# Layer-norm statistics shared between the scalar and vector engines, with modulation waits hoisted and the start-up constant loads delayed

A Trainium2 kernel in raw Bass, reviewed for correctness before it was run.

## The reference

~~~python
import math
import jax, jax.numpy as jnp
from jax import lax
import numpy as np
D_MODEL = 1024
BATCH = 1
SEQ = 256
DEPTH = 2
MIX_WIDTH = D_MODEL
ATT_WIDTH = MIX_WIDTH // 2
FOURIER_WIDTH = MIX_WIDTH - ATT_WIDTH
N_HEADS = 8
HEAD_DIM = ATT_WIDTH // (2 * N_HEADS)
V_HEAD_DIM = 2 * HEAD_DIM
N_FGROUPS = 4
FGROUP_DIM = FOURIER_WIDTH // N_FGROUPS
IN_COLS = 3 * ATT_WIDTH + FOURIER_WIDTH
D_FF = ((8 * D_MODEL + 3 * 256 - 1) // (3 * 256)) * 256
Q_BLOCK = 128
LN_EPS = 1e-5
SUBLN_EPS = 1e-5
ALPHA = (2.0 * DEPTH) ** 0.25
BETA = (8.0 * DEPTH) ** -0.25
LAMBDA_STD = 0.1
def layer_norm(x, g, b):
    x32 = x.astype(jnp.float32)
    mu = jnp.mean(x32, axis=-1, keepdims=True)
    var = jnp.mean(jnp.square(x32 - mu), axis=-1, keepdims=True)
    return ((x32 - mu) * lax.rsqrt(var + LN_EPS) * g + b).astype(x.dtype)
def lambda_init_fn(layer_idx):
    return 0.8 - 0.6 * math.exp(-0.3 * layer_idx)
def diff_attention(q, k, v, lam, lam_init, subln_g):
    B, S = q.shape[0], q.shape[1]
    nb = S // Q_BLOCK
    slopes = jnp.exp2(-8.0 * jnp.arange(1, N_HEADS + 1, dtype=jnp.float32) / N_HEADS)
    kpos = jnp.arange(S, dtype=jnp.float32)
    scale = HEAD_DIM ** -0.5
    qb = q.reshape(B, nb, Q_BLOCK, N_HEADS, 2, HEAD_DIM).transpose(1, 0, 2, 3, 4, 5)
    starts = jnp.arange(nb, dtype=jnp.float32) * Q_BLOCK
    def block(args):
        qi, start = args
        s = jnp.einsum('bqhcd,bkhcd->bhcqk', qi, k).astype(jnp.float32) * scale
        qpos = start + jnp.arange(Q_BLOCK, dtype=jnp.float32)
        dist = jnp.abs(qpos[:, None] - kpos[None, :])
        s = s - slopes[:, None, None, None] * dist[None, None]
        p = jax.nn.softmax(s, axis=-1)
        a = p[:, :, 0] - lam * p[:, :, 1]
        o = jnp.einsum('bhqk,bkhd->bqhd', a.astype(v.dtype), v).astype(jnp.float32)
        o = o * lax.rsqrt(jnp.mean(jnp.square(o), axis=-1, keepdims=True) + SUBLN_EPS)
        o = o * subln_g * (1.0 - lam_init)
        return o.astype(v.dtype)
    out = lax.map(block, (qb, starts))
    return out.transpose(1, 0, 2, 3, 4).reshape(B, S, N_HEADS * V_HEAD_DIM)
def fourier_mix(u, w_f, b_f):
    B, S = u.shape[0], u.shape[1]
    ug = u.reshape(B, S, N_FGROUPS, FGROUP_DIM).astype(jnp.float32)
    f = jnp.fft.fft(ug, axis=3, norm='ortho')
    f = jnp.fft.fft(f, axis=1, norm='ortho').real.astype(u.dtype)
    y = jnp.einsum('bsgc,gcd->bsgd', f, w_f)
    return y.reshape(B, S, FOURIER_WIDTH) + b_f
def swiglu(h, w_gu, w_down):
    gu = jnp.einsum('bsd,df->bsf', h, w_gu)
    g, up = gu[..., :D_FF], gu[..., D_FF:]
    return jnp.einsum('bsf,fd->bsd', jax.nn.silu(g) * up, w_down)
def first_inputs(seed: int = 0) -> dict:
    key = jax.random.key(seed)
    ks = jax.random.split(key, 16)
    f32 = jnp.float32
    nrm = lambda k, shape: jax.random.normal(k, shape, f32)
    return {
        'x': nrm(ks[0], (BATCH, SEQ, D_MODEL)),
        'ln_in_g': 1.0 + 0.01 * nrm(ks[1], (D_MODEL,)),
        'ln_in_b': 0.01 * nrm(ks[2], (D_MODEL,)),
        'w_in': nrm(ks[3], (DEPTH, D_MODEL, IN_COLS)) * D_MODEL ** -0.5,
        'lam_params': LAMBDA_STD * nrm(ks[4], (DEPTH, 4, HEAD_DIM)),
        'subln_g': 1.0 + 0.01 * nrm(ks[5], (DEPTH, V_HEAD_DIM)),
        'w_f': nrm(ks[6], (DEPTH, N_FGROUPS, FGROUP_DIM, FGROUP_DIM)) * FGROUP_DIM ** -0.5,
        'b_f': 0.01 * nrm(ks[7], (DEPTH, FOURIER_WIDTH)),
        'w_o': nrm(ks[8], (DEPTH, MIX_WIDTH, D_MODEL)) * (MIX_WIDTH ** -0.5 * BETA),
        'ln1_g': 1.0 + 0.01 * nrm(ks[9], (DEPTH, D_MODEL)),
        'ln1_b': 0.01 * nrm(ks[10], (DEPTH, D_MODEL)),
        'w_gu': nrm(ks[11], (DEPTH, D_MODEL, 2 * D_FF)) * D_MODEL ** -0.5,
        'w_down': nrm(ks[12], (DEPTH, D_FF, D_MODEL)) * (D_FF ** -0.5 * BETA),
        'ln2_g': 1.0 + 0.01 * nrm(ks[13], (DEPTH, D_MODEL)),
        'ln2_b': 0.01 * nrm(ks[14], (DEPTH, D_MODEL)),
    }
def first_block(x, ln_in_g, ln_in_b, w_in, lam_params, subln_g, w_f, b_f, w_o,
              ln1_g, ln1_b, w_gu, w_down, ln2_g, ln2_b):
    B, S = x.shape[0], x.shape[1]
    h = layer_norm(x, ln_in_g, ln_in_b)
    for l in range(DEPTH):
        lam_init = lambda_init_fn(l)
        proj = jnp.einsum('bsd,de->bse', h, w_in[l])
        q = proj[..., :ATT_WIDTH].reshape(B, S, N_HEADS, 2, HEAD_DIM)
        k = proj[..., ATT_WIDTH:2 * ATT_WIDTH].reshape(B, S, N_HEADS, 2, HEAD_DIM)
        v = proj[..., 2 * ATT_WIDTH:3 * ATT_WIDTH].reshape(B, S, N_HEADS, V_HEAD_DIM)
        u = proj[..., 3 * ATT_WIDTH:]
        lp = lam_params[l].astype(jnp.float32)
        lam = jnp.exp(jnp.sum(lp[0] * lp[1])) - jnp.exp(jnp.sum(lp[2] * lp[3])) + lam_init
        a = diff_attention(q, k, v, lam, lam_init, subln_g[l])
        f = fourier_mix(u, w_f[l], b_f[l])
        mix = jnp.einsum('bse,ed->bsd', jnp.concatenate([a, f], axis=-1), w_o[l])
        h = layer_norm(ALPHA * h + mix, ln1_g[l], ln1_b[l])
        h = layer_norm(ALPHA * h + swiglu(h, w_gu[l], w_down[l]), ln2_g[l], ln2_b[l])
    return h
DEPTH_2 = 1
N_ATTN_HEADS = 8
HEAD_DIM_2 = 64
ATTN_WIDTH = N_ATTN_HEADS * HEAD_DIM_2
N_CONV_GROUPS = 8
CONV_GROUP_DIM = 64
CONV_WIDTH = N_CONV_GROUPS * CONV_GROUP_DIM
CONV_KSIZE = 3
D_FF_2 = 2816
N_SUBLAYERS = 3
N_MOD = 3
EPS = 1e-6
FFN_RES_WEIGHT = 0.5
MIX_IN_WIDTH = 3 * CONV_WIDTH + 3 * ATTN_WIDTH + 2 * D_MODEL
def rmsnorm(x, g):
    xf = x.astype(jnp.float32)
    inv = lax.rsqrt(jnp.mean(xf * xf, axis=-1, keepdims=True) + EPS)
    return (xf * inv).astype(x.dtype) * g
def modulate(x, shift, scale):
    return x * (1 + scale[:, None, :]) + shift[:, None, :]
def swiglu_2(x, w_gu, w_down):
    g, u = jnp.split(x @ w_gu, 2, axis=-1)
    return (jax.nn.silu(g) * u) @ w_down
def short_conv(b_gate, c_gate, xin, conv_w):
    v = c_gate * xin
    S = v.shape[1]
    vp = jnp.pad(v, ((0, 0), (CONV_KSIZE - 1, 0), (0, 0)))
    y = conv_w[0] * vp[:, 0:S, :]
    for k in range(1, CONV_KSIZE):
        y = y + conv_w[k] * vp[:, k:k + S, :]
    return b_gate * y
def stick_breaking_attention(q, k, v):
    S = q.shape[2]
    scale = HEAD_DIM_2 ** -0.5
    qf = q.astype(jnp.float32)
    kf = k.astype(jnp.float32)
    vf = v.astype(jnp.float32)
    outs = []
    for i in range(S // Q_BLOCK):
        start = i * Q_BLOCK
        end = start + Q_BLOCK
        q_blk = qf[:, :, start:end, :]
        k_c = kf[:, :, :end, :]
        v_c = vf[:, :, :end, :]
        z = jnp.einsum('bhqd,bhkd->bhqk', q_blk, k_c) * scale
        t_pos = start + jnp.arange(Q_BLOCK)
        s_pos = jnp.arange(end)
        valid = s_pos[None, :] < t_pos[:, None]
        sp = jnp.where(valid, jax.nn.softplus(z), 0.0)
        rem = lax.cumsum(sp, axis=3, reverse=True) - sp
        log_a = jax.nn.log_sigmoid(z) - rem
        a = jnp.where(valid, jnp.exp(log_a), 0.0)
        outs.append(jnp.einsum('bhqk,bhkd->bhqd', a, v_c))
    return jnp.concatenate(outs, axis=2).astype(q.dtype)
def mixer(u, w_mix_in, b_merge, conv_w, w_conv_out, w_attn_out, w_out):
    B, S, _ = u.shape
    proj = u @ w_mix_in
    idx = [CONV_WIDTH, 2 * CONV_WIDTH, 3 * CONV_WIDTH,
           3 * CONV_WIDTH + ATTN_WIDTH, 3 * CONV_WIDTH + 2 * ATTN_WIDTH,
           3 * CONV_WIDTH + 3 * ATTN_WIDTH, 3 * CONV_WIDTH + 3 * ATTN_WIDTH + D_MODEL]
    cb, cc, cx, q, k, v, ga, gb = jnp.split(proj, idx, axis=-1)
    ya = short_conv(cb, cc, cx, conv_w) @ w_conv_out
    def heads(t):
        return t.reshape(B, S, N_ATTN_HEADS, HEAD_DIM_2).transpose(0, 2, 1, 3)
    o = stick_breaking_attention(heads(q), heads(k), heads(v))
    o = o.transpose(0, 2, 1, 3).reshape(B, S, ATTN_WIDTH)
    yb = o @ w_attn_out
    merged = jax.nn.sigmoid(ga + b_merge[0]) * ya + jax.nn.sigmoid(gb + b_merge[1]) * yb
    return merged @ w_out
def second_inputs(seed: int = 0) -> dict:
    key = jax.random.key(seed)
    ks = jax.random.split(key, 24)
    f32 = jnp.float32
    L, D = DEPTH_2, D_MODEL
    def nrm(k, shape, s):
        return jax.random.normal(k, shape, f32) * s
    return {
        "x": nrm(ks[0], (BATCH, SEQ, D), 1.0),
        "c": nrm(ks[1], (BATCH, D), 1.0),
        "w_ada": nrm(ks[2], (L, D, N_SUBLAYERS * N_MOD * D), 0.5 * D ** -0.5),
        "b_ada": nrm(ks[3], (L, N_SUBLAYERS * N_MOD * D), 0.02),
        "norm1_g": 1.0 + nrm(ks[4], (L, D), 0.02),
        "ffn1_w_gu": nrm(ks[5], (L, D, 2 * D_FF_2), D ** -0.5),
        "ffn1_w_down": nrm(ks[6], (L, D_FF_2, D), D_FF_2 ** -0.5),
        "norm2_g": 1.0 + nrm(ks[7], (L, D), 0.02),
        "w_mix_in": nrm(ks[8], (L, D, MIX_IN_WIDTH), D ** -0.5),
        "b_merge": nrm(ks[9], (L, 2, D), 0.02),
        "conv_w": nrm(ks[10], (L, CONV_KSIZE, CONV_WIDTH), CONV_KSIZE ** -0.5),
        "w_conv_out": nrm(ks[11], (L, CONV_WIDTH, D), CONV_WIDTH ** -0.5),
        "w_attn_out": nrm(ks[12], (L, ATTN_WIDTH, D), ATTN_WIDTH ** -0.5),
        "w_out": nrm(ks[13], (L, D, D), D ** -0.5),
        "norm3_g": 1.0 + nrm(ks[14], (L, D), 0.02),
        "ffn2_w_gu": nrm(ks[15], (L, D, 2 * D_FF_2), D ** -0.5),
        "ffn2_w_down": nrm(ks[16], (L, D_FF_2, D), D_FF_2 ** -0.5),
        "final_g": 1.0 + nrm(ks[17], (D,), 0.02),
    }
def second_block(x, c, w_ada, b_ada, norm1_g, ffn1_w_gu, ffn1_w_down, norm2_g,
              w_mix_in, b_merge, conv_w, w_conv_out, w_attn_out, w_out,
              norm3_g, ffn2_w_gu, ffn2_w_down, final_g):
    B = x.shape[0]
    c_act = jax.nn.silu(c)
    h = x
    for l in range(DEPTH_2):
        mod = (c_act @ w_ada[l] + b_ada[l]).reshape(B, N_SUBLAYERS, N_MOD, D_MODEL)
        u = modulate(rmsnorm(h, norm1_g[l]), mod[:, 0, 0], mod[:, 0, 1])
        h = h + FFN_RES_WEIGHT * mod[:, 0, 2][:, None, :] * swiglu_2(u, ffn1_w_gu[l], ffn1_w_down[l])
        u = modulate(rmsnorm(h, norm2_g[l]), mod[:, 1, 0], mod[:, 1, 1])
        y = mixer(u, w_mix_in[l], b_merge[l], conv_w[l], w_conv_out[l], w_attn_out[l], w_out[l])
        h = h + mod[:, 1, 2][:, None, :] * y
        u = modulate(rmsnorm(h, norm3_g[l]), mod[:, 2, 0], mod[:, 2, 1])
        h = h + FFN_RES_WEIGHT * mod[:, 2, 2][:, None, :] * swiglu_2(u, ffn2_w_gu[l], ffn2_w_down[l])
    return rmsnorm(h, final_g)
def setup_inputs(seed=0):
    out = dict(first_inputs(seed))
    for name, value in second_inputs(seed + 1).items():
        if name != "x":
            out[name + "_2"] = value
    return out
def reference(
    x, ln_in_g, ln_in_b, w_in, lam_params, subln_g, w_f, b_f, w_o, ln1_g, ln1_b, w_gu, w_down,
    ln2_g, ln2_b, c_2, w_ada_2, b_ada_2, norm1_g_2, ffn1_w_gu_2, ffn1_w_down_2, norm2_g_2,
    w_mix_in_2, b_merge_2, conv_w_2, w_conv_out_2, w_attn_out_2, w_out_2, norm3_g_2,
    ffn2_w_gu_2, ffn2_w_down_2, final_g_2,
):
    x = first_block(
        x, ln_in_g, ln_in_b, w_in, lam_params, subln_g, w_f, b_f, w_o, ln1_g, ln1_b, w_gu,
        w_down, ln2_g, ln2_b,
    )
    return second_block(
        x, c_2, w_ada_2, b_ada_2, norm1_g_2, ffn1_w_gu_2, ffn1_w_down_2, norm2_g_2, w_mix_in_2,
        b_merge_2, conv_w_2, w_conv_out_2, w_attn_out_2, w_out_2, norm3_g_2, ffn2_w_gu_2,
        ffn2_w_down_2, final_g_2,
    )
_drawn_inputs = setup_inputs
def setup_inputs(seed=0):
    import zlib
    import numpy as np
    out = dict(_drawn_inputs(seed))
    spreads = {}
    factors = {'ln_in_g': 4.515,
     'ln_in_b': 3.253,
     'lam_params': 4.548,
     'subln_g': 8.0,
     'b_f': 8.0,
     'ln1_g': 3.511,
     'ln1_b': 3.409,
     'ln2_g': 3.604,
     'ln2_b': 3.498,
     'norm1_g_2': 8.0,
     'norm2_g_2': 7.262,
     'b_merge_2': 8.0,
     'norm3_g_2': 64.0,
     'final_g_2': 7.961,
     'w_attn_out_2': 3.144}
    for name, (base, spread) in spreads.items():
        noise = np.random.default_rng([zlib.crc32(name.encode()), seed]).standard_normal(out[name].shape)
        drawn = base * np.exp(spread * noise) if base else spread * noise
        out[name] = __import__('jax').numpy.asarray(drawn.astype(out[name].dtype))
    for name, factor in factors.items():
        out[name] = (out[name] * factor).astype(out[name].dtype)
    return out
~~~

## The kernel before

This version passed the check below.

Parts that the change does not touch are left out, as marked.

~~~python
import math
from contextlib import ExitStack
import numpy as np
import concourse.bass as bass
from concourse import mybir
F32 = mybir.dt.float32
F32R = mybir.dt.float32r
BF16 = mybir.dt.bfloat16
ALU = mybir.AluOpType
ACT = mybir.ActivationFunctionType
AX_X = mybir.AxisListType.X
P = 128
S = 256
D = 1024
KT = D // P
DEPTH = 2
HEADS = 8
ATT = 512
HD = 32
VD = 64
GROUPS = 4
FF = 2816
FT = FF // (2 * P)
SLOTS = 3
CH = 2048
LAYER_CHUNKS = 8 + 4 + 3 * FT
MIX_CHUNKS = 20 + 2 + 2 + 4
N_CHUNKS = DEPTH * LAYER_CHUNKS + 2 * 3 * FT + MIX_CHUNKS
ADA_COLS = 384
ADA_TILES = 9 * D // ADA_COLS
ADA_STEPS = FT - 3
MODS = 3 * KT
ALPHA = (2.0 * DEPTH) ** 0.25
LN_EPS = 1e-5
SUBLN_EPS = 1e-5
RMS_EPS = 1e-6
LN1_G, LN1_B, LN2_G, LN2_B, B_F, SUBLN, ONE_MINUS_LI, LAM_INIT, LAM_ROWS = 0, 8, 16, 24, 32, 36, 37, 38, 39
LAYER_COLS = LAM_ROWS + 4 * HD
LNI_G, LNI_B, C_COL, B_ADA, NORM_G, B_MERGE, CONV_W, FINAL_G = 0, 8, 16, 24, 96, 120, 136, 148
COMMON_COLS = FINAL_G + 8
IDENT, ONES_D, TRI, ONES, MASK, DFT_S, DFT_C = 0, 128, 256, 384, 512, 896, 1920
CONST_COLS = DFT_C + 256
DIST, SLOPES = 0, 512
CONST16_COLS = SLOPES + HEADS * P
V0, V1, Q0, K0, Q1, K1, U0, U1, O0, G0 = 0, 1, 2, 3, 4, 5, 6, 7, 8, 12
def fused_blocks(nc, xT, stream, ada, w_f, layer_params, common_params, consts32, consts16, outT):
    with ExitStack() as ctx:
        def sb(name, shape, dt=F32):
            return ctx.enter_context(nc.sbuf_tensor(name, shape, dt))
        def sem(name):
            return ctx.enter_context(nc.semaphore(name))
# ... lines 52 to 67 left out
        gates = sb("gates", [P, 3, KT])
        mean = sb("mean", [P, S])
        var = sb("var", [P, S])
        rstd = sb("rstd", [P, S])
        small = sb("small", [P, 128])
        partial = sb("partial", [P, 2, S])
# ... lines 74 to 128 left out
        B = [ctx.enter_context(nc.psum_tensor(f"bank{i}", [P, 512], F32)) for i in range(8)]
        STATS = B[7]
        RES = [B[4], B[5], B[2], B[3]]
        raw_landed = [sem(f"raw_landed{i}") for i in range(SLOTS)]
        hi_ready = sem("hi_ready")
        lo_ready = sem("lo_ready")
# ... lines 135 to 144 left out
        ada_reduced = sem("ada_reduced")
        ada_kept = sem("ada_kept")
        c_act_ready = sem("c_act_ready")
        mods_step = sem("mods_step")
        proj_evac = sem("proj_evac")
        resid_done = sem("resid_done")
        squares_done = sem("squares_done")
        partial_done = sem("partial_done")
        stats_done = sem("stats_done")
        mean_ready = sem("mean_ready")
        mean2_ready = sem("mean2_ready")
        var_raw = sem("var_raw")
        var_ready = sem("var_ready")
        std_ready = sem("std_ready")
# ... lines 159 to 223 left out
        MIX_T = (DEPTH * LAYER_CHUNKS + 3 * FT) // SLOTS
        FFN1_T = DEPTH * LAYER_CHUNKS // SLOTS
        assert LAYER_CHUNKS % SLOTS == 0 and (3 * FT) % SLOTS == 0
        LT = LAYER_CHUNKS // SLOTS
        block = ctx.enter_context(nc.Block())
        @block.sync
        def _(sp):
            for j in range(4):
                sp.dma_start(state[:, 2 * j:2 * j + 2, 0, :],
                             xT[2 * j * P:(2 * j + 2) * P, :].rearrange("(k p) n -> p k n", p=P))\
                  .then_inc(x_landed[j], 16)
            for s in range(SLOTS):
                sp.dma_start(raw[s][:, :], stream[s]).then_inc(raw_landed[s], 16)
                if s == 1:
                    sp.dma_start(c32[:, 0:ONES_D], consts32[:, 0:ONES_D]).then_inc(consts_landed, 16)
                    sp.dma_start(c32[:, TRI:], consts32[:, TRI:]).then_inc(consts_landed, 16)
            with sp.Fori(1, N_CHUNKS // SLOTS) as t:
                for s in range(SLOTS):
                    sp.wait_ge(lo_ready, 3 * t + (s - 2))
                    sp.dma_start(raw[s][:, :], stream[bass.ds(3 * t + s, 1)].rearrange("a p n -> (a p) n"))\
                      .then_inc(raw_landed[s], 16)
            for c in range(N_CHUNKS // SLOTS * SLOTS, N_CHUNKS):
                sp.wait_ge(lo_ready, c - 2)
                sp.dma_start(raw[c % SLOTS][:, :], stream[c]).then_inc(raw_landed[c % SLOTS], 16)
            for j in range(4):
                sp.wait_ge(out_ready, 2 * j + 2)
                sp.dma_start(outT[2 * j * P:(2 * j + 2) * P, :].rearrange("(k p) n -> p k n", p=P),
                             state[:, 2 * j:2 * j + 2, 1, :]).then_inc(stored, 16)
            sp.wait_ge(stored, 64)
        @block.gpsimd
        def _(pool):
            pool.dma_start(cp[:, :], common_params).then_inc(common_landed, 16)
            pool.dma_start(c16[:, :], consts16).then_inc(alibi_landed, 16)
            pool.dma_start(ada_raw, ada[0]).then_inc(ada_landed, 16)
            with pool.Fori(1, ADA_TILES) as a:
                pool.wait_ge(ada_step, KT * a)
                pool.dma_start(ada_raw, ada[bass.ds(a, 1)].rearrange("a p k n -> (a p) k n")).then_inc(ada_landed, 16)
        @block.tensor
        def _(pe):
            def passes(out, wh, wl, xh, xl, natural, start, stop):
                if natural:
                    pairs = ((xh, wh), (xh, wl), (xl, wh))
                else:
                    pairs = ((wh, xh), (wh, xl), (wl, xh))
                for i, (stationary, moving) in enumerate(pairs):
                    last = nc.tensor.matmul(out, stationary, moving, start=start and i == 0,
                                            stop=stop and i == 2, skip_group_check=True)
                return last
            def projection(t, j, bank, xh, xl, ks=range(KT), order=tuple(range(KT)), natural=False, before=None):
                if ks[0] == 0:
                    pe.wait_ge(lo_ready, 3 * t + (j + 1))
                wh, wl = chunk(w_hi, j % SLOTS, KT), chunk(w_lo, j % SLOTS, KT)
                for i in ks:
                    k = order[i]
                    if before is not None:
                        before(k)
# ... lines 280 to 309 left out
            def stats(n, rms):
                a = slice(1, 2) if rms else slice(0, 2)
                out = STATS[:, S:2 * S] if rms else STATS[:, :]
                pe.wait_ge(partial_done, 6 * n + 5)
                nc.tensor.matmul(out, ones_over_d, partial[:, a, :].rearrange("p a n -> p (a n)"), start=True,
                                 stop=False)
                pe.wait_ge(partial_done, 6 * n + 6)
                nc.tensor.matmul(out, ones_over_d, partial_last[:, a, :].rearrange("p a n -> p (a n)"), start=False,
                                 stop=True).then_inc(stats_done, 1)
            def ffn_down(t, j, step, first=False, last_step=False, n_out=None, rms=False):
                pe.wait_ge(lo_ready, 3 * t + (j + 1))
# ... lines 321 to 472 left out
            EV = 8 * DEPTH
# ... lines 474 to 544 left out
            ffn(MIX_T, MIX_CHUNKS, 3, 7, 8, True)
        @block.scalar
        def _(act):
            def split(t, j, first=False):
                act.wait_ge(raw_landed[j % SLOTS], landed(t, j))
                if not first:
                    act.wait_ge(chunk_done, 3 * t + (j - 2))
                nc.scalar.activation(w_hi[j % SLOTS][:, :], raw[j % SLOTS][:, :], ACT.Copy).then_inc(hi_ready, 1)
            def squares(n, j, ready):
                ready(j)
                nc.scalar.activation(state[:, 2 * j:2 * j + 2, 1, :], state[:, 2 * j:2 * j + 2, 0, :], ACT.Square)\
                    .then_inc(squares_done, 1)
            def squares_of_pairs(n, m, t, j):
                split(t, j + 3)
                squares(n, 0, after_residual(m))
                squares(n, 1, after_residual(m))
                split(t, j + 4)
                squares(n, 2, after_residual(m))
                split(t, j + 5)
                squares(n, 3, after_residual(m))
            def after_residual(m):
                return lambda j: act.wait_ge(resid_done, 4 * m + (j + 1))
            def norm(n, shift, full):
                act.wait_ge(var_ready, n + 1)
                nc.scalar.activation(rstd[:, :], var[:, :], ACT.Sqrt).then_inc(std_ready, 1)
                for k in range(KT):
                    act.wait_ge(scaled, 8 * n + (k + 1))
                    nc.scalar.activation(x_hi[:, k, :], state[:, k, 1, :], ACT.Identity, bias=shift(k))\
                        .then_inc(x_hi_ready, 1)
                    if full:
                        nc.scalar.activation(state[:, k, 0, :], state[:, k, 1, :], ACT.Identity, bias=shift(k))\
                            .then_inc(full_ready, 1)
            def ffn(t, j, f, final=False):
                def after_gate(t, j, step, first=False):
                    act.wait_ge(chunk_done, 3 * t + (j + 1))
                    if not first:
                        act.wait_ge(hidden_ready, step)
                    nc.scalar.activation(gate_act, B[0][:, :], ACT.Silu).then_inc(silu_done, 1)
                def hidden_hi(step, out=hid_hi):
                    act.wait_ge(hidden_ready, step + 1)
                    nc.scalar.activation(out[:, :, :].rearrange("p k n -> p (k n)"), hidden, ACT.Copy)\
                        .then_inc(hid_hi_ready, 1)
                def step(t, j, n):
                    after_gate(t, j, n)
                    split(t, j + 3)
                    split(t, j + 4)
                    act.wait_ge(chunk_done, 3 * t + (j + 3))
# ... lines 592 to 619 left out
            with act.Fori(0, DEPTH) as l:
# ... lines 621 to 672 left out
                for m in range(2):
                    last = nc.scalar.activation(on_s[:, m, :], B[4 + m][:, :], ACT.Square)
                last.then_inc(osq_done, 1)
                keep_P(2)
                act.wait_ge(head_step, 3 * l + 2)
                nc.scalar.activation(head_std, head_var, ACT.Sqrt).then_inc(head_std_ready, 1)
                mix_fourier(0)
                keep_P(3)
                for g in range(1, 4):
                    mix_fourier(g)
                for m in range(2):
                    act.wait_ge(onT_done, 2 * l + (m + 1))
                    nc.scalar.activation(mix_hi[:, 0:4, m * P:(m + 1) * P],
                                         B[2 + m][:, :].rearrange("p (e n) -> p e n", e=4), ACT.Copy,
                                         scale=subg).then_inc(mix_a_hi, 1)
                squares_of_pairs(2 * l + 1, 2 * l, t, O0)
                norm(2 * l + 1, lambda k: lp[:, LN1_B + k:LN1_B + k + 1], True)
                split(t, O0 + 6)
                ffn(t, G0, l)
                for j in range(4):
                    squares(2 * l + 2, j, after_residual(2 * l + 1))
                split(t, LAYER_CHUNKS + 1)
                norm(2 * l + 2, lambda k: lp[:, LN2_B + k:LN2_B + k + 1], True)
            for j in range(4):
                act.wait_ge(x_ready, 8 * 4 + 2 * j + 2)
                act.wait_ge(full_ready, 8 * 4 + 2 * j + 2)
                squares(5, j, lambda j: None)
            act.wait_ge(ada_kept, 1)
            norm(5, lambda k: mods[:, k:k + 1], False)
            split(FFN1_T, 2)
            ffn(FFN1_T, 0, 2)
            for j in range(4):
                squares(6, j, after_residual(4))
            split(FFN1_T, 3 * FT + 1)
            act.wait_ge(ada_kept, 2)
            norm(6, lambda k: mods[:, 24 + k:25 + k], False)
            t = MIX_T
            split(t, 2)
            for j in range(6):
                act.wait_ge(chunk_done, 3 * t + j + 1)
                bank = B[j % 2][:, :].rearrange("p (m n) -> p m n", m=2)
                if j < 2:
                    out, scale = v_s[:, :, j * S:(j + 1) * S], 1.0
                elif j % 2 == 0:
                    out, scale = qT[:, j - 2:j, :], VD ** -0.5
                else:
                    out, scale = kT[:, j - 3:j - 1, :], 1.0
                nc.scalar.activation(out, bank, ACT.Copy, scale=scale).then_inc(proj_evac, 1)
                split(t, j + 3)
            def log1p_exp(h):
                act.wait_ge(z_done, h + 1)
                if h >= 2:
                    act.wait_ge(z_read, h - 1)
                buf = remain[:, h % 2, :]
                nc.scalar.activation(buf, B[2 + h % 2][:, 0:384], ACT.Abs).then_inc(soft_step, 1)
                act.wait_ge(soft_step, 3 * h + 1)
                nc.scalar.activation(buf, buf, ACT.Exp, scale=-1.0).then_inc(soft_step, 1)
                act.wait_ge(soft_step, 3 * h + 2)
# ... lines 731 to 753 left out
                            .then_inc(proj_evac, 1)
                    split(t, j + 3)
            for n in range(4):
                conv_round(n)
            for j in range(12, 20):
                act.wait_ge(chunk_done, 3 * t + j + 1)
                for n in range(2):
                    tile = 2 * (j % 4) + n
                    which = (j - 12) // 4
                    last = nc.scalar.activation((sig_a, sig_b)[which][:, tile, :], B[j % 2][:, n * S:(n + 1) * S],
                                                ACT.Sigmoid,
                                                bias=cp[:, B_MERGE + 8 * which + tile:B_MERGE + 8 * which + tile + 1])
                last.then_inc(proj_evac, 1)
                split(t, j + 3)
            for j in range(20, 22):
                split(t, j + 3)
            for j in range(22, 24):
                for q in range(2):
                    p = 2 * (j - 22) + q
                    act.wait_ge(merged_done, p + 1)
                    nc.scalar.activation(x_hi[:, 2 * p:2 * p + 2, :], branch[:, 2 * p:2 * p + 2, :], ACT.Copy)\
                        .then_inc(merged_hi, 1)
                split(t, j + 3)
            squares_of_pairs(7, 5, t, 24)
            act.wait_ge(ada_kept, 3)
            norm(7, lambda k: mods[:, 48 + k:49 + k], False)
            split(t, 30)
            ffn(MIX_T, MIX_CHUNKS, 3, final=True)
            for j in range(4):
                squares(8, j, after_residual(6))
            act.wait_ge(var_ready, 9)
            nc.scalar.activation(rstd[:, :], var[:, :], ACT.Sqrt).then_inc(std_ready, 1)
        @block.vector
        def _(dve):
            def split(t, j):
                dve.wait_ge(hi_ready, 3 * t + (j + 1))
                nc.vector.tensor_tensor(w_lo[j % SLOTS][:, :], raw[j % SLOTS][:, :],
                                        w_hi[j % SLOTS][:, :].bitcast(F32), ALU.subtract).then_inc(lo_ready, 1)
            def norm_stats(n, eps, rms):
                dve.wait_ge(stats_done, n + 1)
                if rms:
                    nc.vector.tensor_scalar(var[:, :], STATS[:, S:2 * S], eps, None, ALU.add).then_inc(var_ready, 1)
                else:
                    nc.vector.tensor_copy(mean[:, :], STATS[:, 0:S]).then_inc(mean_ready, 1)
                    dve.wait_ge(mean_ready, n + 1)
                    nc.vector.scalar_tensor_tensor(var[:, :], mean[:, :], -1.0, mean[:, :], ALU.mult, ALU.mult)\
                        .then_inc(mean2_ready, 1)
                    dve.wait_ge(mean2_ready, n + 1)
                    nc.vector.tensor_tensor(var[:, :], STATS[:, S:2 * S], var[:, :], ALU.add).then_inc(var_raw, 1)
                    dve.wait_ge(var_raw, n + 1)
                    nc.vector.tensor_scalar(var[:, :], var[:, :], 0.0, eps, ALU.max, ALU.add).then_inc(var_ready, 1)
            def norm(n, gain, shift, rms):
                norm_stats(n, RMS_EPS if rms else LN_EPS, rms)
                def center(k):
                    nc.vector.tensor_tensor(state[:, k, 1, :], state[:, k, 0, :], mean[:, :], ALU.subtract)\
                        .then_inc(centered, 1)
                if not rms:
                    center(0)
                    center(1)
                dve.wait_ge(std_ready, n + 1)
                nc.vector.reciprocal(rstd[:, :], rstd[:, :]).then_inc(rstd_ready, 1)
                dve.wait_ge(rstd_ready, n + 1)
                for k in range(KT + 1):
                    if k < KT:
                        if not rms:
                            dve.wait_ge(centered, 8 * n + (k + 1))
                        nc.vector.scalar_tensor_tensor(state[:, k, 1, :], state[:, k, 0 if rms else 1, :], gain(k),
                                                       rstd[:, :], ALU.mult, ALU.mult).then_inc(scaled, 1)
                        if not rms and k + 2 < KT:
                            center(k + 2)
                    if k >= 1:
                        dve.wait_ge(x_hi_ready, 8 * n + k)
                        nc.vector.scalar_tensor_tensor(x_lo[:, k - 1, :], state[:, k - 1, 1, :], shift(k - 1),
                                                       x_hi[:, k - 1, :].bitcast(F32), ALU.add, ALU.subtract)\
                            .then_inc(x_ready, 1)
            def residual(j, add, ready):
                ready(j)
                bank = RES[j][:, :].rearrange("p (m n) -> p m n", m=2)
                if add is None:
                    last = nc.vector.scalar_tensor_tensor(state[:, 2 * j:2 * j + 2, 0, :],
                                                          state[:, 2 * j:2 * j + 2, 0, :], ALPHA, bank, ALU.mult,
                                                          ALU.add)
                else:
                    for m in range(2):
                        k = 2 * j + m
                        last = nc.vector.scalar_tensor_tensor(state[:, k, 0, :], bank[:, m, :], gates[:, add, k:k + 1],
                                                              state[:, k, 0, :], ALU.mult, ALU.add)
                last.then_inc(resid_done, 1)
            def accumulate(n, j, rms):
                a = slice(1, 2) if rms else slice(0, 2)
                dve.wait_ge(squares_done, 4 * n + (j + 1))
                if j == 3:
                    nc.vector.tensor_tensor(partial_last[:, a, :], state[:, 6, a, :], state[:, 7, a, :], ALU.add)\
                        .then_inc(partial_done, 1)
                    return
                for k in (2 * j, 2 * j + 1):
# ... lines 850 to 853 left out
                    nc.vector.tensor_tensor(partial[:, a, :], state[:, 0, a, :] if k == 1 else partial[:, a, :],
                                            state[:, k, a, :], ALU.add).then_inc(partial_done, 1)
            def residual_sums(n, add, ready, rms=False):
                for j in range(4):
                    residual(j, add, ready)
                    if j >= 1:
                        accumulate(n, j - 1, rms)
                accumulate(n, 3, rms)
            def residual_sums_of_pairs(n, add, t, j, rms=False):
                ready = lambda b: dve.wait_ge(chunk_done, 3 * t + (j + b + 1))
                residual(0, add, ready)
                residual(1, add, ready)
                split(t, j + 3)
                accumulate(n, 0, rms)
                accumulate(n, 1, rms)
                residual(2, add, ready)
                split(t, j + 4)
                accumulate(n, 2, rms)
                residual(3, add, ready)
                accumulate(n, 3, rms)
                split(t, j + 5)
            def keep_mods(f):
                dve.wait_ge(ada_reduced, f + 1)
                nc.vector.tensor_tensor(mods[:, bass.ds(MODS * f, MODS)], B[6][:, 0:MODS],
                                        cp[:, bass.ds(MODS * f + B_ADA, MODS)], ALU.add).then_inc(ada_kept, 1)
            def ffn(t, j, f, with_ada, final=False):
                def after_up(t, j, n, first=False):
                    dve.wait_ge(chunk_done, 3 * t + (j + 2))
                    dve.wait_ge(silu_done, n + 1)
                    if not first:
                        dve.wait_ge(hid_ready, n)
                    nc.vector.tensor_tensor(hidden, gate_act, B[1][:, :], ALU.mult).then_inc(hidden_ready, 1)
                def hidden_lo(n, hi=hid_hi, lo=hid_lo):
                    dve.wait_ge(hidden_ready, n + 1)
                    dve.wait_ge(hid_hi_ready, n + 1)
                    nc.vector.tensor_tensor(lo[:, :, :].rearrange("p k n -> p (k n)"), hidden,
                                            hi[:, :, :].rearrange("p k n -> p (k n)").bitcast(F32), ALU.subtract)\
                        .then_inc(hid_ready, 1)
                def ada_tile(i):
                    a = ADA_STEPS * f + i
                    acc = ada_acc[:, bass.ds(ADA_COLS * i, ADA_COLS)]
                    dve.wait_ge(ada_landed, 16 * a + 16)
                    nc.vector.tensor_scalar(acc, ada_raw[:, 0, :], c_act[:, 0:1], None, ALU.mult).then_inc(ada_step, 1)
                    for k in range(1, KT):
                        dve.wait_ge(ada_step, KT * a + k)
                        nc.vector.scalar_tensor_tensor(acc, ada_raw[:, k, :], c_act[:, k:k + 1], acc, ALU.mult,
                                                       ALU.add).then_inc(ada_step, 1)
                def step(t, j, n, i):
                    split(t, j + 3)
# ... lines 903 to 938 left out
            with dve.Fori(0, DEPTH) as l:
# ... lines 940 to 943 left out
                rows = lp[:, LAM_ROWS:LAM_ROWS + 4 * HD]
                nc.vector.tensor_tensor(lam_prod, rows[:, 0:2 * HD], rows[:, 2 * HD:4 * HD], ALU.mult)\
                    .then_inc(lam_step, 1)
                dve.wait_ge(lam_step, 2 * l + 1)
                nc.vector.reduce_sum(lam_sum, lam_prod.rearrange("p (a n) -> p a n", a=2), AX_X)\
                    .then_inc(lam_step, 1)
                nc.vector.tensor_scalar(subg, lp[:, SUBLN:SUBLN + 1], lp[:, ONE_MINUS_LI:ONE_MINUS_LI + 1], None,
                                        ALU.mult)
                def unit_max(h, c):
                    dve.wait_ge(scores_done, 16 * l + (2 * h + c + 1))
                    nc.vector.reduce_max(row_max[:, c, :], B[2 + c][:, :].rearrange("p (m n) -> p m n", m=2), AX_X)\
                        .then_inc(row_max_done, 1)
                def unit_neg(h, c):
                    dve.wait_ge(row_max_done, 16 * l + (2 * h + c + 1))
                    nc.vector.tensor_scalar(neg_max[:, c, :], row_max[:, c, :], -1.0, None, ALU.mult)\
                        .then_inc(neg_max_ready, 1)
                def unit_combine(h, m):
# ... lines 961 to 963 left out
                    dve.wait_ge(inv_ready, u + 1)
                    nc.vector.tensor_scalar(probs[:, m, 1, :], probs[:, m, 1, :], inv_sums[:, m, 1:2], lam, ALU.mult,
                                            ALU.mult).then_inc(second_ready, 1)
                    dve.wait_ge(second_ready, u + 1)
                    if h >= 1:
                        dve.wait_ge(aT_done, 8 * l + h)
                    nc.vector.scalar_tensor_tensor(a_s[:, m, :], probs[:, m, 0, :], inv_sums[:, m, 0:1],
                                                   probs[:, m, 1, :], ALU.mult, ALU.subtract).then_inc(a_ready, 1)
                def keep_aT(h):
                    dve.wait_ge(aT_done, 8 * l + (h + 1))
# ... lines 974 to 982 left out
                def mix_fourier(g):
                    dve.wait_ge(mix_f_hi, 4 * l + (g + 1))
                    nc.vector.scalar_tensor_tensor(mix_lo[:, 4 + g, :], B[1][:, 0:S], lp[:, B_F + g:B_F + g + 1],
                                                   mix_hi[:, 4 + g, :].bitcast(F32), ALU.add, ALU.subtract)\
                        .then_inc(mix_f_ready, 1)
                for j in (V1, Q0, K0):
                    split(t, j + 3)
                dve.wait_ge(lam_exp_ready, l + 1)
                nc.vector.tensor_scalar(lam, lam_exp[:, 0:1], lam_exp[:, 1:2], lp[:, LAM_INIT:LAM_INIT + 1],
                                        ALU.subtract, ALU.add)
                for s in range(9):
                    if s >= 1:
# ... lines 995 to 1010 left out
                dve.wait_ge(head_step, 3 * l + 1)
                nc.vector.tensor_scalar(head_var, head_ms, 1.0 / VD, SUBLN_EPS, ALU.mult, ALU.add)\
                    .then_inc(head_step, 1)
                dve.wait_ge(head_std_ready, l + 1)
                nc.vector.reciprocal(head_rstd, head_std).then_inc(head_step, 1)
                dve.wait_ge(head_step, 3 * l + 3)
                for m in range(2):
                    nc.vector.tensor_tensor(on_s[:, m, :].rearrange("p (h n) -> p h n", n=VD),
                                            B[4 + m][:, :].rearrange("p (h n) -> p h n", n=VD),
                                            head_rstd[:, 8 * m:8 * m + 8].unsqueeze(2).broadcast_to([P, 8, VD]),
                                            ALU.mult).then_inc(on_ready, 1)
                keep_f(1)
                mix_fourier(0)
# ... lines 1024 to 1028 left out
                for m in range(2):
                    dve.wait_ge(mix_a_hi, 2 * l + (m + 1))
                    out = mix_lo[:, 0:4, m * P:(m + 1) * P]
                    nc.vector.scalar_tensor_tensor(out, B[2 + m][:, :].rearrange("p (e n) -> p e n", e=4), subg,
                                                   mix_hi[:, 0:4, m * P:(m + 1) * P].bitcast(F32), ALU.mult,
                                                   ALU.subtract).then_inc(mix_a_ready, 1)
                dve.wait_ge(full_ready, 16 * l + 8)
                residual_sums_of_pairs(2 * l + 1, None, t, O0)
                norm(2 * l + 1, lambda k: lp[:, LN1_G + k:LN1_G + k + 1], lambda k: lp[:, LN1_B + k:LN1_B + k + 1],
                     False)
                split(t, O0 + 6)
                ffn(t, G0, l, True)
                dve.wait_ge(full_ready, 16 * l + 16)
                residual_sums(2 * l + 2, None, after_down(t, LAYER_CHUNKS - 1, l))
                split(t, LAYER_CHUNKS + 1)
                norm(2 * l + 2, lambda k: lp[:, LN2_G + k:LN2_G + k + 1], lambda k: lp[:, LN2_B + k:LN2_B + k + 1],
                     False)
                keep_mods(l)
            def modulation(i):
                dve.wait_ge(ada_kept, i + 1)
                nc.vector.scalar_tensor_tensor(gains[:, i, :], mods[:, MODS * i + KT:MODS * i + 2 * KT], 1.0,
                                               cp[:, NORM_G + KT * i:NORM_G + KT * i + KT], ALU.add, ALU.mult)\
                    .then_inc(mods_step, 1)
                nc.vector.tensor_scalar(gates[:, i, :], mods[:, MODS * i + 2 * KT:MODS * i + 3 * KT],
                                        1.0 if i == 1 else 0.5, None, ALU.mult).then_inc(mods_step, 1)
            modulation(0)
            modulation(1)
            def modulated_norm(n, i):
                dve.wait_ge(mods_step, 2 * i + 2)
                norm(n, lambda k: gains[:, i, k:k + 1], lambda k: mods[:, 24 * i + k:24 * i + k + 1], True)
            dve.wait_ge(full_ready, 8 * 5)
            for j in range(4):
                accumulate(5, j, True)
            modulated_norm(5, 0)
            split(FFN1_T, 2)
            ffn(FFN1_T, 0, 2, True)
            residual_sums(6, 0, after_down(FFN1_T, 3 * FT - 1, 2), rms=True)
            split(FFN1_T, 3 * FT + 1)
            modulated_norm(6, 1)
            keep_mods(2)
            modulation(2)
            t = MIX_T
            split(t, 2)
            dve.wait_ge(consts_landed, 32)
            nc.vector.memset(vpad[:, :, 0:2], 0.0).then_inc(pads_ready, 1)
            for j in range(6):
                split(t, j + 3)
            def softplus(h):
                dve.wait_ge(soft_step, 3 * h + 3)
                if h >= 3:
                    dve.wait_ge(rem_done, h - 2)
                z, small_log = B[2 + h % 2][:, 0:384], remain[:, h % 2, :]
                nc.vector.scalar_tensor_tensor(soft[:, h % 3, :], z, 0.0, small_log, ALU.max, ALU.add)\
                    .then_inc(soft_raw, 1)
                if h >= 3:
                    dve.wait_ge(o2_done, h - 2)
                nc.vector.scalar_tensor_tensor(log_a[:, h % 3, :], z, 0.0, small_log, ALU.min, ALU.subtract)\
                    .then_inc(z_read, 1)
                dve.wait_ge(soft_raw, h + 1)
                nc.vector.tensor_tensor(soft[:, h % 3, :], soft[:, h % 3, :], mask, ALU.mult)\
                    .then_inc(masked_ready, 1)
            def subtract_remainder(h):
                dve.wait_ge(rem_done, h + 1)
                dve.wait_ge(z_read, h + 1)
                nc.vector.tensor_tensor(log_a[:, h % 3, :], log_a[:, h % 3, :], B[4 + h % 2][:, 0:384],
                                        ALU.subtract).then_inc(log_a_ready, 1)
            def mask_a(h):
                dve.wait_ge(a_exp_ready, h + 1)
                nc.vector.tensor_tensor(log_a[:, h % 3, :], log_a[:, h % 3, :], mask, ALU.mult).then_inc(a2_ready, 1)
            def heads_lo(p):
                dve.wait_ge(o2_hi, p + 1)
                nc.vector.tensor_tensor(mix_lo[:, p, :], B[6 + p % 2][:, 0:S], mix_hi[:, p, :].bitcast(F32),
                                        ALU.subtract).then_inc(o2_ready, 1)
            def conv(i):
                dve.wait_ge(chunk_done, 3 * t + 11 + i)
                dve.wait_ge(proj_evac, 8 * DEPTH + 10)
                nc.vector.tensor_tensor(vpad[:, 2 * i:2 * i + 2, 2:S + 2],
                                        B[i][:, :].rearrange("p (m n) -> p m n", m=2), gate_c[:, 2 * i:2 * i + 2, :],
                                        ALU.mult).then_inc(cx_evac, 1)
                dve.wait_ge(cx_evac, i + 1)
                dve.wait_ge(pads_ready, 1)
                for n in (2 * i, 2 * i + 1):
                    y = conv_y[:, n, :]
                    tap = [cp[:, CONV_W + 4 * w + n:CONV_W + 4 * w + n + 1] for w in range(3)]
                    nc.vector.tensor_scalar(y, vpad[:, n, 0:S], tap[0], None, ALU.mult).then_inc(conv_step, 1)
                    for w in (1, 2):
                        dve.wait_ge(conv_step, 4 * n + w)
                        nc.vector.scalar_tensor_tensor(y, vpad[:, n, w:w + S], tap[w], y, ALU.mult, ALU.add)\
                            .then_inc(conv_step, 1)
                    dve.wait_ge(conv_step, 4 * n + 3)
                    nc.vector.tensor_tensor(y, y, gate_b[:, n, :], ALU.mult).then_inc(conv_step, 1)
            for s in range(12):
                if 3 <= s < HEADS + 3:
# ... lines 1122 to 1133 left out
            for n in range(4):
                dve.wait_ge(conv_hi, n + 1)
                nc.vector.tensor_tensor(mix_lo[:, 4 + n, :], conv_y[:, n, :], mix_hi[:, 4 + n, :].bitcast(F32),
                                        ALU.subtract).then_inc(conv_ready, 1)
            for j in range(12, 20):
                split(t, j + 3)
            for j, banks in ((20, B[2:4]), (21, B[4:6])):
                dve.wait_ge(chunk_done, 3 * t + j + 1)
                dve.wait_ge(proj_evac, 8 * DEPTH + 18)
                for q in range(2):
                    p = 2 * (j - 20) + q
                    nc.vector.tensor_tensor(branch[:, 2 * p:2 * p + 2, :],
                                            banks[q][:, :].rearrange("p (m n) -> p m n", m=2),
                                            sig_a[:, 2 * p:2 * p + 2, :], ALU.mult).then_inc(branch_a, 1)
                split(t, j + 3)
            for j, banks in ((22, B[6:8]), (23, B[0:2])):
                dve.wait_ge(chunk_done, 3 * t + j + 1)
                for q in range(2):
                    p = 2 * (j - 22) + q
                    nc.vector.tensor_tensor(sig_b[:, 2 * p:2 * p + 2, :],
                                            banks[q][:, :].rearrange("p (m n) -> p m n", m=2),
                                            sig_b[:, 2 * p:2 * p + 2, :], ALU.mult).then_inc(branch_b, 1)
                for q in range(2):
                    p = 2 * (j - 22) + q
                    dve.wait_ge(branch_a, p + 1)
                    dve.wait_ge(branch_b, p + 1)
                    nc.vector.tensor_tensor(branch[:, 2 * p:2 * p + 2, :], branch[:, 2 * p:2 * p + 2, :],
                                            sig_b[:, 2 * p:2 * p + 2, :], ALU.add).then_inc(merged_done, 1)
                for q in range(2):
                    p = 2 * (j - 22) + q
                    dve.wait_ge(merged_done, p + 1)
                    dve.wait_ge(merged_hi, p + 1)
                    nc.vector.tensor_tensor(x_lo[:, 2 * p:2 * p + 2, :], branch[:, 2 * p:2 * p + 2, :],
                                            x_hi[:, 2 * p:2 * p + 2, :].bitcast(F32), ALU.subtract)\
                        .then_inc(merged_ready, 1)
                split(t, j + 3)
            residual_sums_of_pairs(7, 1, t, 24, rms=True)
            modulated_norm(7, 2)
            split(t, 30)
            ffn(MIX_T, MIX_CHUNKS, 3, False, final=True)
            residual_sums(8, 2, after_down(MIX_T, MIX_CHUNKS + 3 * FT - 1, 3), rms=True)
            norm_stats(8, RMS_EPS, True)
            dve.wait_ge(std_ready, 9)
            nc.vector.reciprocal(rstd[:, :], rstd[:, :]).then_inc(rstd_ready, 1)
            dve.wait_ge(rstd_ready, 9)
            for k in range(KT):
                nc.vector.scalar_tensor_tensor(state[:, k, 1, :], state[:, k, 0, :],
                                               cp[:, FINAL_G + k:FINAL_G + k + 1], rstd[:, :], ALU.mult,
                                               ALU.mult).then_inc(out_ready, 1)
def _tiles(w, kt, cols):
    k, n = w.shape
    a = w.reshape(k // (kt * P), kt, P, n // cols, cols)
    return a.transpose(0, 3, 2, 1, 4).reshape(-1, P, kt * cols)
def _ffn_chunks(w_gu, w_down):
    gate, up, down = _tiles(w_gu[:, :FF], KT, 256), _tiles(w_gu[:, FF:], KT, 256), _tiles(w_down, 2, D)
    order = [gate[0], up[0], gate[1], up[1], down[0]]
    for i in range(2, FT):
        order += [gate[i], up[i], down[i - 1]]
    return order + [down[FT - 1]]
def _columns(v):
# ... lines 1194 to 1218 left out
def kernel(**inputs):
# ... lines 1220 to 1267 left out
    ins = [nc.dram_tensor(k, v.shape, mybir.dt.from_np(v.dtype), kind="ExternalInput").ap() for k, v in arrays.items()]
    outT = nc.dram_tensor("outT", (D, S), F32, kind="ExternalOutput").ap()
# ... lines 1270 to 1273 left out
~~~

## The change

The change shortens the serial chain between the statistics matmul and the normalisation. The scalar engine squares the mean straight out of the statistics bank into `rstd`, while the vector engine copies the mean to SBUF, so the vector engine saves one instruction and one wait on itself. The waits on `ada_kept` and `mods_step` move ahead of the squares and sums, off the critical stretch. At start-up the gpsimd queue holds back the ALiBi constants and the first modulation tile until the second weight chunk has landed.

~~~diff
--- before.py
+++ after.py
@@ -252,8 +252,9 @@
             sp.wait_ge(stored, 64)
         @block.gpsimd
         def _(pool):
             pool.dma_start(cp[:, :], common_params).then_inc(common_landed, 16)
+            pool.wait_ge(raw_landed[1], 16)
             pool.dma_start(c16[:, :], consts16).then_inc(alibi_landed, 16)
             pool.dma_start(ada_raw, ada[0]).then_inc(ada_landed, 16)
             with pool.Fori(1, ADA_TILES) as a:
                 pool.wait_ge(ada_step, KT * a)
@@ -564,8 +565,11 @@
                 squares(n, 3, after_residual(m))
             def after_residual(m):
                 return lambda j: act.wait_ge(resid_done, 4 * m + (j + 1))
             def norm(n, shift, full):
+                if full:
+                    act.wait_ge(stats_done, n + 1)
+                    nc.scalar.activation(rstd[:, :], STATS[:, 0:S], ACT.Square).then_inc(mean2_ready, 1)
                 act.wait_ge(var_ready, n + 1)
                 nc.scalar.activation(rstd[:, :], var[:, :], ACT.Sqrt).then_inc(std_ready, 1)
                 for k in range(KT):
                     act.wait_ge(scaled, 8 * n + (k + 1))
@@ -692,20 +696,20 @@
                 for j in range(4):
                     squares(2 * l + 2, j, after_residual(2 * l + 1))
                 split(t, LAYER_CHUNKS + 1)
                 norm(2 * l + 2, lambda k: lp[:, LN2_B + k:LN2_B + k + 1], True)
+            act.wait_ge(ada_kept, 1)
             for j in range(4):
                 act.wait_ge(x_ready, 8 * 4 + 2 * j + 2)
                 act.wait_ge(full_ready, 8 * 4 + 2 * j + 2)
                 squares(5, j, lambda j: None)
-            act.wait_ge(ada_kept, 1)
             norm(5, lambda k: mods[:, k:k + 1], False)
             split(FFN1_T, 2)
             ffn(FFN1_T, 0, 2)
+            act.wait_ge(ada_kept, 2)
             for j in range(4):
                 squares(6, j, after_residual(4))
             split(FFN1_T, 3 * FT + 1)
-            act.wait_ge(ada_kept, 2)
             norm(6, lambda k: mods[:, 24 + k:25 + k], False)
             t = MIX_T
             split(t, 2)
             for j in range(6):
@@ -773,10 +777,10 @@
                     act.wait_ge(merged_done, p + 1)
                     nc.scalar.activation(x_hi[:, 2 * p:2 * p + 2, :], branch[:, 2 * p:2 * p + 2, :], ACT.Copy)\
                         .then_inc(merged_hi, 1)
                 split(t, j + 3)
+            act.wait_ge(ada_kept, 3)
             squares_of_pairs(7, 5, t, 24)
-            act.wait_ge(ada_kept, 3)
             norm(7, lambda k: mods[:, 48 + k:49 + k], False)
             split(t, 30)
             ffn(MIX_T, MIX_CHUNKS, 3, final=True)
             for j in range(4):
@@ -794,13 +798,11 @@
                 if rms:
                     nc.vector.tensor_scalar(var[:, :], STATS[:, S:2 * S], eps, None, ALU.add).then_inc(var_ready, 1)
                 else:
                     nc.vector.tensor_copy(mean[:, :], STATS[:, 0:S]).then_inc(mean_ready, 1)
-                    dve.wait_ge(mean_ready, n + 1)
-                    nc.vector.scalar_tensor_tensor(var[:, :], mean[:, :], -1.0, mean[:, :], ALU.mult, ALU.mult)\
-                        .then_inc(mean2_ready, 1)
                     dve.wait_ge(mean2_ready, n + 1)
-                    nc.vector.tensor_tensor(var[:, :], STATS[:, S:2 * S], var[:, :], ALU.add).then_inc(var_raw, 1)
+                    nc.vector.tensor_tensor(var[:, :], STATS[:, S:2 * S], rstd[:, :], ALU.subtract)\
+                        .then_inc(var_raw, 1)
                     dve.wait_ge(var_raw, n + 1)
                     nc.vector.tensor_scalar(var[:, :], var[:, :], 0.0, eps, ALU.max, ALU.add).then_inc(var_ready, 1)
             def norm(n, gain, shift, rms):
                 norm_stats(n, RMS_EPS if rms else LN_EPS, rms)
@@ -1053,11 +1055,11 @@
                                         1.0 if i == 1 else 0.5, None, ALU.mult).then_inc(mods_step, 1)
             modulation(0)
             modulation(1)
             def modulated_norm(n, i):
-                dve.wait_ge(mods_step, 2 * i + 2)
                 norm(n, lambda k: gains[:, i, k:k + 1], lambda k: mods[:, 24 * i + k:24 * i + k + 1], True)
             dve.wait_ge(full_ready, 8 * 5)
+            dve.wait_ge(mods_step, 4)
             for j in range(4):
                 accumulate(5, j, True)
             modulated_norm(5, 0)
             split(FFN1_T, 2)
@@ -1166,8 +1168,9 @@
                     nc.vector.tensor_tensor(x_lo[:, 2 * p:2 * p + 2, :], branch[:, 2 * p:2 * p + 2, :],
                                             x_hi[:, 2 * p:2 * p + 2, :].bitcast(F32), ALU.subtract)\
                         .then_inc(merged_ready, 1)
                 split(t, j + 3)
+            dve.wait_ge(mods_step, 6)
             residual_sums_of_pairs(7, 1, t, 24, rms=True)
             modulated_norm(7, 2)
             split(t, 30)
             ffn(MIX_T, MIX_CHUNKS, 3, False, final=True)
~~~

## The check

The check is the build for the chip, then a run in the instruction-level simulator with its race detector on. The run must end, and the outputs must be finite and agree with the reference within bounds. The ways it can end:

A. it passes
B. a data race: two accesses to the same memory (SBUF, PSUM or DRAM) that nothing orders, a PSUM bank conflict among them
C. a semaphore race: a wait that different increments can meet, or an increment or clear that is not ordered with a wait and can change what the wait sees
D. deadlock or hang: instructions wait on each other for ever, whether the build finds the cycle, the simulator stops, or the run times out
E. NaN or inf turns up in an output or on the way
F. wrong values: finite, but they differ from the reference by more than the check allows
G. a read of memory that was never written or still holds another tile's data, or an access out of bounds
H. the build refuses the kernel: no space, an operand or instruction that the hardware rules do not allow, or a check of the builder such as low-precision accumulation
I. the chip stops the program with an error

## The review, before the run

**Statistics bank (least trust).** `STATS` is `B[7]`, one 2 KiB bank. PE fills it and signals `stats_done`. Two engines now leave on that same count:

- ACT: `act.wait_ge(stats_done, n + 1)`, then `activation(rstd[:, :], STATS[:, 0:S], ACT.Square)`.
- DVE: `dve.wait_ge(stats_done, n + 1)`, then `tensor_copy(mean[:, :], STATS[:, 0:S])`.

Both read all 128 partitions of bank 7. DVE waits for `mean2_ready` only after its copy, and ACT never waits for `mean_ready`. So nothing orders the two reads in norms 0 to 4.

No bytes are written, so this is not an ordinary hazard. But the Trainium skill, "PSUM — Partial Sum Buffer", says two engines on one bank and quadrant collide even when both only read, and that a colliding read can return wrong data.

DVE often runs a `split` before `norm_stats`, so ACT may finish first in practice. That is timing, not a semaphore. The visible older ACT/DVE pairs on one bank are chained: `mix_a_hi` before DVE rereads `B[2 + m]`, `o2_hi` before `heads_lo`, and `soft_step` before `softplus`. This pair is not. Moving the copy below the `mean2_ready` wait would close it.

**DVE's second read.** `STATS[:, S:2 * S]` is read after `mean2_ready`, so it follows ACT's read. A later PE write ordered after that DVE read also follows ACT's read.

**`rstd` reuse.** ACT's Square overwrites what DVE read in the previous norm. ACT has already passed `act.wait_ge(scaled, 8 * n + (k + 1))` with k = 7 for that norm, so those reads are over. Sqrt overwrites the square after `var_ready`, which follows `var_raw` and hence the subtract. Safe.

**`mean` after the removed wait.** `center(0)` reads `mean` after DVE waits on `var_raw`, which a later DVE instruction raises. The old code already relies on in-order completion: in the gated `residual` only `last` increments, and `subg` has no increment at all. Safe.

**Counts.** `mean2_ready` now rises once per ACT norm with `full`. Inside the loop that is n = 2l+1 and 2l+2, giving 1 to 4. Norm 0 is left out of the listing, but `full_ready` reaching 8 before layer 0's residual implies it is full too. DVE waits for n+1 in exactly these five norms. The rms norms touch neither side.

**Deadlock.** ACT's new wait on `stats_done` is implied by the old wait on `var_ready`, and ACT's squares precede it. The `ada_kept` waits for 1, 2 and 3 come after DVE's `keep_mods(0)`, `keep_mods(1)` and `keep_mods(2)` in dependency order. None of those needs the ACT work now behind the wait.

**`mods_step`.** Two increments per `modulation` give 4 after the first two and 6 after the third. The wait for 4 precedes norms 5 and 6 and residuals using gates 0 and 1. The wait for 6 precedes norm 7 and the last residual. Safe.

**gpsimd wait.** The first load of `raw[1]` is unconditional, so 16 is reached. Slot 1 is reloaded only after `lo_ready` shows the chunk consumed, so two loads cannot mix to make 16. The later increment to 32 cannot undo a `>=` wait.

**Operands and numerics.** The subtract has one PSUM and one SBUF input, all float32 [128, 256]. `E[x²] − mean²` is the same formula, still clamped at 0. No unwritten read was found.

Whether the check fails depends on its bank rule covering two reads. The access pair itself is plainly unordered.

A 0.29, B 0.61, C 0.03, D 0.03, E 0.01, F 0.01, G 0.01, H 0.01, I 0.00

Forecast: B

## The result

The version failed with a data race.

~~~text
PsumBankConflict: PSUM bank conflict (core 0): DVE READ(bank7) and the earlier Activation READ(bank7) both use PSUM bank 7, partitions 0-31, and nothing orders them: the earlier instruction is Activation instruction #9 and engine DVE is only synchronized with Activation instructions through #8. Two engines may not access one 2048-byte PSUM bank within the same 32-partition quadrant at the same time, reads included and whether or not their bytes overlap (here partitions 0-127 on Activation and 0-127 on DVE): the bank is one single-ported RAM per partition and the hardware does not arbitrate. On trn2 the NEFF runs to completion and NRT reports TRAINIUM_NC_ERROR_TYPE_PSUM_COLLISION (NRT_EXEC_COMPLETED_WITH_ERR, code 1004), a colliding read can return corrupted data and a colliding Activation or DVE write is mostly dropped; measured for every pairing of a PE write, an Activation read or write and a DVE read or write in one block, clean across quadrants and across banks. Order the two with a semaphore wait, or put them on different banks. (neuron-cc's scheduler fences such pairs, in a pass concourse does not run; Tile serializes the accesses to each PSUM bank.)
Prior Instruction I-4592 : ACT Activation wait:S[stats_done]>=1 out=[dt.float32@rstd_set:[[256, 128], [1, 256]]] in=[dt.float32@bank7_set:[[512, 128], [1, 256]], 0, 1, 0] func=ActivationFunctionType.Square  update:S[mean2_ready]++1
Current Instruction I-5650 : DVE TensorCopy wait:S[stats_done]>=1 out=[dt.float32@mean_set:[[256, 128], [1, 256]]] in=[dt.float32@bank7_set:[[512, 128], [1, 256]]]  update:S[mean_ready]++1
~~~

## The repair

A later version passed the same check. Against the failing version:

~~~diff
--- before.py
+++ after.py
@@ -560,21 +560,18 @@
                 squares(n, 0, after_residual(m))
                 squares(n, 1, after_residual(m))
                 split(t, j + 4)
                 squares(n, 2, after_residual(m))
                 split(t, j + 5)
                 squares(n, 3, after_residual(m))
             def after_residual(m):
                 return lambda j: act.wait_ge(resid_done, 4 * m + (j + 1))
             def norm(n, shift, full):
-                if full:
-                    act.wait_ge(stats_done, n + 1)
-                    nc.scalar.activation(rstd[:, :], STATS[:, 0:S], ACT.Square).then_inc(mean2_ready, 1)
                 act.wait_ge(var_ready, n + 1)
                 nc.scalar.activation(rstd[:, :], var[:, :], ACT.Sqrt).then_inc(std_ready, 1)
                 for k in range(KT):
                     act.wait_ge(scaled, 8 * n + (k + 1))
                     nc.scalar.activation(x_hi[:, k, :], state[:, k, 1, :], ACT.Identity, bias=shift(k))\
                         .then_inc(x_hi_ready, 1)
                     if full:
                         nc.scalar.activation(state[:, k, 0, :], state[:, k, 1, :], ACT.Identity, bias=shift(k))\
                             .then_inc(full_ready, 1)
@@ -793,21 +790,23 @@
                 dve.wait_ge(hi_ready, 3 * t + (j + 1))
                 nc.vector.tensor_tensor(w_lo[j % SLOTS][:, :], raw[j % SLOTS][:, :],
                                         w_hi[j % SLOTS][:, :].bitcast(F32), ALU.subtract).then_inc(lo_ready, 1)
             def norm_stats(n, eps, rms):
                 dve.wait_ge(stats_done, n + 1)
                 if rms:
                     nc.vector.tensor_scalar(var[:, :], STATS[:, S:2 * S], eps, None, ALU.add).then_inc(var_ready, 1)
                 else:
                     nc.vector.tensor_copy(mean[:, :], STATS[:, 0:S]).then_inc(mean_ready, 1)
+                    dve.wait_ge(mean_ready, n + 1)
+                    nc.vector.scalar_tensor_tensor(var[:, :], mean[:, :], -1.0, mean[:, :], ALU.mult, ALU.mult)\
+                        .then_inc(mean2_ready, 1)
                     dve.wait_ge(mean2_ready, n + 1)
-                    nc.vector.tensor_tensor(var[:, :], STATS[:, S:2 * S], rstd[:, :], ALU.subtract)\
-                        .then_inc(var_raw, 1)
+                    nc.vector.tensor_tensor(var[:, :], STATS[:, S:2 * S], var[:, :], ALU.add).then_inc(var_raw, 1)
                     dve.wait_ge(var_raw, n + 1)
                     nc.vector.tensor_scalar(var[:, :], var[:, :], 0.0, eps, ALU.max, ALU.add).then_inc(var_ready, 1)
             def norm(n, gain, shift, rms):
                 norm_stats(n, RMS_EPS if rms else LN_EPS, rms)
                 def center(k):
                     nc.vector.tensor_tensor(state[:, k, 1, :], state[:, k, 0, :], mean[:, :], ALU.subtract)\
                         .then_inc(centered, 1)
                 if not rms:
                     center(0)
~~~

## Which parts matter

Each of these was run through the same check:

- only the part of the repair at lines 569 to 571 (from `if full:`) of the failing version: deadlocked ("DeadlockException: Deadlock detected! / simulate(): machine quiescent with 46 timeline(s) still parked — deadlock: /   core 0 I-152: parked on DeviceAcquire { device: Engine { engine: PE, component: WAIT_STAGE }, role: OTHER, parts: DeviceParts { mask: 65535, mode: 0 } }")
- only the part of the repair at lines 802 to 804 (from `dve.wait_ge(mean2_ready, n + 1)`) of the failing version: failed with a data race, as before

## Why

In `norm`, ACT gained two lines under `if full:`. It waits with `act.wait_ge(stats_done, n + 1)` and then runs `nc.scalar.activation(rstd[:, :], STATS[:, 0:S], ACT.Square)`.

On DVE, `norm_stats` opens with `dve.wait_ge(stats_done, n + 1)` and then runs `nc.vector.tensor_copy(mean[:, :], STATS[:, 0:S])`. `STATS` is `B[7]`. The two reads are released by the same PE increment and neither waits for the other. The next wait in DVE's path, `dve.wait_ge(mean2_ready, n + 1)`, would order DVE after the Square, but it stands one line below the copy.

The message shows this pair. Both instructions wait on `stats_done` >= 1, so n is 0 and this is norm 0. The prior instruction is the ACT Square, which updates `mean2_ready`. The current one is the DVE TensorCopy, which updates `mean_ready`. Both cover partitions 0-127 of bank 7. DVE is synchronized with ACT through #8, and the Square is #9, so DVE's knowledge of ACT stops one instruction short. No byte is written in the bank. The rule is per bank and quadrant, reads included.

The repair has two parts, and both are needed.

- **ACT part.** It deletes the wait and the Square, so ACT no longer reads bank 7 for the statistics. This removes the conflict itself rather than hiding it, because in the code printed DVE becomes the bank's only reader in these norms.
- **DVE part.** It restores the wait on `mean_ready` and the `scalar_tensor_tensor` that forms −mean² in `var` from SBUF and raises `mean2_ready`. It also turns the subtract of `rstd` back into an add of `var`. It replaces the value and the increment that the ACT part takes away.

The partial runs agree.

With the ACT part alone the run deadlocked. In DVE's `norm_stats` the wait on `mean2_ready` stands after the copy and before the line that raises `var_ready`. The increment it needs stood in ACT's `norm`, just before `act.wait_ge(var_ready, n + 1)`, and is now gone. DVE therefore waits for an increment that no visible line makes, and ACT waits for `var_ready` behind it. The printed deadlock line names a parked PE instruction and not `mean2_ready`, so this chain is read from the code.

With the DVE part alone the data race came back, because ACT's read of the bank is still there.

The other edits stay in the version that passed: the gpsimd wait on `raw_landed[1]`, the hoisted `ada_kept` waits and the moved `mods_step` waits. They have nothing to do with the fault.

A smaller change would keep the split of work and move the `mean` copy below `dve.wait_ge(mean2_ready, n + 1)`, so that both DVE reads follow ACT's read. Not run.

Two things are not settled. The run reports only norm 0. Norms 1 to 4 have the same two lines, and DVE's preceding `split` waits only on an ACT `split` that stands before the Square, so by the code they would conflict too. It is also not shown whether the checker would accept `center(0)` reading `mean` with only `var_raw` waited on, since the repair restores the wait on `mean_ready`.

## On a chip

It could do harm on a chip. The Trainium skill's page "PSUM — Partial Sum Buffer" reports, as measured on trn2, that a ScalarE read and a VectorE read overlapping on one bank and quadrant raise the collision error (status 1004) and mostly return wrong data. Whether these two reads would in fact overlap in time is not shown, but nothing in the code prevents it.

## The review in hindsight

The review was right about the outcome and the cause. The deciding step was to set the two waits side by side and see that both engines leave on the same `stats_done` count, and then to note that "DVE waits for `mean2_ready` only after its copy, and ACT never waits for `mean_ready`."

It did not stop at "No bytes are written". It applied the bank rule, which counts reads against reads, and named bank 7 and the exact instruction pair that the tool later printed. It also refused to take DVE's preceding `split` as an order. That refusal was sound: the `hi_ready` increment that `split` waits for comes from an ACT instruction before the Square.

It found the gpsimd wait and the moved `ada_kept` and `mods_step` waits safe, and they remain in the version that passed. It also called the removal of the wait on `mean_ready` safe; the repair restores that wait, so no run tests this. Its remark that moving the copy would close the gap is still not run.

## What to carry to other kernels

When work is moved from one engine to another and its operand is in PSUM, list every engine that now touches that bank and look for a semaphore wait between each pair of their accesses, reads against reads included. Two engines released by the same producer's semaphore are not ordered with each other by that semaphore, and a wait placed after the first access does not protect that access. When such a move is undone, restore the semaphore's increment together with the work: removing only the ACT part here left the run deadlocked.
